# A change to a kernel

A Trainium2 kernel in raw Bass. Each change is traced through the code before it is run; then its result is given, and at the end why.

## The inputs

From the reference program:

~~~python
D_MODEL = 1024
BATCH = 1
SEQ = 512
DEPTH = 2
N_MIXERS = 2
EPS = 1e-6
BLOCK = 128
SWA_HEADS = 16
SWA_KV_HEADS = 2
SWA_HEAD_DIM = 64
WINDOW = 128
SWA_GROUP = SWA_HEADS // SWA_KV_HEADS
SWA_QKV_DIM = (SWA_HEADS + 2 * SWA_KV_HEADS) * SWA_HEAD_DIM
DIFF_HEADS = 8
DIFF_HEAD_DIM = 64
DIFF_QKV_DIM = 3 * DIFF_HEADS * 2 * DIFF_HEAD_DIM
D_FF = 2816
CONV_WIDTH = 3
N_A_LAYERS = (DEPTH + 1) // 2
N_B_LAYERS = DEPTH // 2
kernel_name = "hybrid_swa_sink_diffattn_alibi_convffn"
_drawn_inputs = setup_inputs
def setup_inputs(seed: int = 0) -> dict:
    key = jax.random.key(seed)
    ks = jax.random.split(key, 24)
    f32 = jnp.float32
    def nrm(k, shape, scale):
        return jax.random.normal(k, shape, f32) * scale
    def gain(k, shape):
        return 1.0 + 0.02 * jax.random.normal(k, shape, f32)
    return {
        "x": jax.random.normal(ks[0], (BATCH, SEQ, D_MODEL), f32),
        "mix_pre_g": gain(ks[1], (DEPTH, D_MODEL)),
        "mix_post_g": gain(ks[2], (DEPTH, D_MODEL)),
        "ffn_pre_g": gain(ks[3], (DEPTH, D_MODEL)),
        "ffn_post_g": gain(ks[4], (DEPTH, D_MODEL)),
        "swa_w_qkv": nrm(ks[5], (N_A_LAYERS, D_MODEL, SWA_QKV_DIM), D_MODEL ** -0.5),
        "swa_sinks": nrm(ks[6], (N_A_LAYERS, SWA_HEADS), 1.0),
        "swa_w_o": nrm(ks[7], (N_A_LAYERS, SWA_HEADS * SWA_HEAD_DIM, D_MODEL),
                        (SWA_HEADS * SWA_HEAD_DIM) ** -0.5),
        "diff_w_qkv": nrm(ks[8], (N_B_LAYERS, D_MODEL, DIFF_QKV_DIM), D_MODEL ** -0.5),
        "diff_lam_q1": nrm(ks[9], (N_B_LAYERS, DIFF_HEAD_DIM), 0.1),
        "diff_lam_k1": nrm(ks[10], (N_B_LAYERS, DIFF_HEAD_DIM), 0.1),
        "diff_lam_q2": nrm(ks[11], (N_B_LAYERS, DIFF_HEAD_DIM), 0.1),
        "diff_lam_k2": nrm(ks[12], (N_B_LAYERS, DIFF_HEAD_DIM), 0.1),
        "diff_subln_g": gain(ks[13], (N_B_LAYERS, 2 * DIFF_HEAD_DIM)),
        "diff_w_o": nrm(ks[14], (N_B_LAYERS, DIFF_HEADS * 2 * DIFF_HEAD_DIM, D_MODEL),
                         (DIFF_HEADS * 2 * DIFF_HEAD_DIM) ** -0.5),
        "ffn_w_up": nrm(ks[15], (DEPTH, D_MODEL, 2 * D_FF), D_MODEL ** -0.5),
        "ffn_conv_w": nrm(ks[16], (DEPTH, CONV_WIDTH, 2 * D_FF), CONV_WIDTH ** -0.5),
        "ffn_conv_b": nrm(ks[17], (DEPTH, 2 * D_FF), 0.01),
        "ffn_w_down": nrm(ks[18], (DEPTH, D_FF, D_MODEL), D_FF ** -0.5),
    }
def setup_inputs(seed=0):
    import zlib
    import numpy as np
    out = dict(_drawn_inputs(seed))
    spreads = {}
    factors = {'ffn_post_g': 3.284,
     'diff_lam_q1': 20.456,
     'diff_lam_k1': 49.253,
     'diff_subln_g': 40.024,
     'ffn_conv_b': 4.377,
     'diff_lam_q2': 8.0,
     'diff_lam_k2': 8.0}
    for name, (base, spread) in spreads.items():
        noise = np.random.default_rng([zlib.crc32(name.encode()), seed]).standard_normal(out[name].shape)
        drawn = base * np.exp(spread * noise) if base else spread * noise
        out[name] = __import__('jax').numpy.asarray(drawn.astype(out[name].dtype))
    for name, factor in factors.items():
        out[name] = (out[name] * factor).astype(out[name].dtype)
    return out
~~~

## The kernel

This version passes the check below. Parts that the changes do not touch are left out, as marked.

~~~python
import math
from contextlib import ExitStack
import concourse.bass as bass
from concourse import mybir
ALU = mybir.AluOpType
ACT = mybir.ActivationFunctionType
F32 = mybir.dt.float32
F32R = mybir.dt.float32r
P = 128
EPS = 1e-6
BANK = 512
HI, LO = 0, 1
RING = 4
MASKED = -1e37
FLT_MAX = 3.4028234663852886e38
def build(nc, x, mix_pre_g, mix_post_g, ffn_pre_g, ffn_post_g, swa_w_qkv, swa_sinks, swa_w_o,
          diff_w_qkv, diff_lam_q1, diff_lam_k1, diff_lam_q2, diff_lam_k2, diff_subln_g, diff_w_o,
          ffn_w_up, ffn_conv_w, ffn_conv_b, ffn_w_down, out):
    _, S, D = x.shape
    KD = D // P
    TT = S // P
    DH = 64
    SWA_H = swa_sinks.shape[1]
    SWA_G = 2
    DIFF_H = D // (2 * DH)
    FF = ffn_w_down.shape[1]
    KF = FF // P
    TAPS = ffn_conv_w.shape[1]
    STEPS = SWA_H // SWA_G
# ... lines 30 to 33 left out
    WIN = 128
    units = []
    def stage_units(n):
        first = len(units)
        units.extend([None] * n)
        return first
    U_QKV = [0, 0]
    U_WO, U_UP, U_DOWN = [0, 0], [0, 0], [0, 0]
    U_QKV[0] = stage_units(2 + STEPS)
    U_WO[0] = stage_units(KD)
    U_UP[0] = stage_units(2 * KF)
    U_DOWN[0] = stage_units(KF)
    U_V1 = stage_units(8)
    U_QKV[1] = stage_units(2 * DIFF_H)
    U_WO[1] = stage_units(KD)
    U_UP[1] = stage_units(2 * KF)
    U_DOWN[1] = stage_units(KF)
# ... lines 51 to 65 left out
    x_v = x[0].rearrange("(m p) d -> m p d", p=P)
    out_v = out[0].rearrange("(m p) d -> m p d", p=P)
    with ExitStack() as ctx:
        top = [(nc.sbuf_base + 31) // 32 * 32]
        def place(name, cols, dt, at=None):
            off = top[0] if at is None else at
            t = nc.alloc_sbuf_tensor_at(name, [P, cols], dt, offset=off)
            if at is None:
                top[0] += cols * 4
            return t, off + cols * 4
# ... lines 76 to 79 left out
        small_t, _ = place("small", 896, F32)
        region = top[0]
        actT_t, region_end = place("actT", 2 * KF * S, F32R, at=region)
        oT_t, e = place("oT", 2 * KD * S, F32R, at=region)
# ... lines 84 to 91 stand in the diff
        prod_t, e = place("gated", 2 * S, F32, at=e)
        rows_t, e = place("conv_rows", 2 * (TAPS + 1) * P, F32, at=attn - 4 * 4 * 2 * UCOLS)
        lamv_t, e = place("lambda_vectors", 4 * DH, F32, at=e)
        k0_t, e = place("kT0", S, F32, at=attn)
        v0_t, e = place("v0", S, F32, at=e)
        vT0_t, e = place("vT0", S, F32, at=e)
        q0_t, e = place("qT0", S, F32, at=e)
        p0_t, e = place("probs0", 8 * 2 * WIN, F32, at=e)
# ... lines 100 to 106 stand in the diff
        k1_t, e = place("kT1", S, F32, at=e)
        CW = P * TT * (TT + 1) // 2
        p1_t, e = place("probs1", 2 * CW, F32, at=e)
        at1_t, e = place("probsT1", CW, F32, at=e)
        on1_t, e = place("o1", S, F32, at=e)
        oc1_t, e = place("o1_clamped", S, F32, at=e)
        bias1_t, e = place("alibi1", S, F32, at=e)
        assert e <= nc.sbuf_usable_end, (e, nc.sbuf_usable_end)
        hT = hT_t[:, :].rearrange("p (s k t) -> p s k t", s=2, k=KD)
        w_ring = w_ring_t[:, :].rearrange("p (r s n) -> p r s n", r=RING, s=2)
# ... lines 117 to 122 stand in the diff
        prod = prod_t[:, :].rearrange("p (b t) -> p b t", b=2)
        conv_rows = rows_t[0:2 * KF, :].rearrange("c (l w p) -> c l w p", l=2, p=P)
        lamv = lamv_t[:, :].rearrange("p (a d) -> p a d", a=4)
        probs0 = p0_t[:, :].rearrange("p (g n w) -> p g n w", g=2, n=TT)
        probsT0 = at0_t[:, :].rearrange("p (b q) -> p b q", q=P)
        alibi0 = bias0_t[:, :].rearrange("p (b g w) -> p b g w", b=2, g=2)
# ... lines 129 to 132 left out
        cut = [0]
# ... lines 134 to 138 left out
        ident = small(P)
        conv_c = small(2 * (TAPS + 1) * 2 * KF).rearrange("p (l w c) -> p l w c", l=2, w=TAPS + 1)
        sinks = small(SWA_H)
        neg_sinks = small(SWA_H)
        subln = small(1)
# ... lines 144 to 149 left out
        ss_y = small(2 * TT)
        ms_y = small(TT)
        r_y = small(TT)
        ss_x = small(TT)
        ms_x = small(TT)
        r_x = small(TT)
# ... lines 156 to 167 left out
        ps_t = ctx.enter_context(nc.psum_tensor("ps", [P, 8 * BANK], F32))
        ps = ps_t[:, :].rearrange("p (b n) -> p b n", b=8)
        U_BANK, S_BANK, T_BANK, O_BANK = 0, 2, 5, 7
        NS, NT = 3, 2
        def sem(name):
            return ctx.enter_context(nc.semaphore(name))
        x_landed = [sem(f"x_landed{m}") for m in range(TT)]
        small_landed = sem("small_landed")
# ... lines 176 to 180 left out
        w_lo = sem("w_lo")
# ... lines 182 to 188 left out
        y_sq = sem("y_sq")
        y_ms = sem("y_ms")
        y_rs = sem("y_rs")
        y_gained = sem("y_gained")
        x_new = sem("x_new")
        x_sq = sem("x_sq")
        x_ms = sem("x_ms")
        x_rs = sem("x_rs")
        x_scaled = sem("x_scaled")
        x_turned = sem("x_turned")
        h_hi = sem("h_hi")
        h_lo = sem("h_lo")
        qk_out = sem("qk_out")
# ... lines 202 to 204 left out
        scored = sem("scored")
# ... lines 206 to 214 left out
        pv_done = sem("pv_done")
# ... lines 216 to 225 left out
        conv_done = sem("conv_done")
# ... lines 227 to 229 left out
        act_lo = sem("act_lo")
        NORMS = 5
        QK0 = [0, 2 + STEPS]
        BLOCKS = [
            [[(0, 0), (0, 1)], [(1, 0), (1, 1)], [(0, 2), (0, 3)], [(1, 2), (1, 3)]],
            [[(0, 0), (0, 1)], [(1, 0), (1, 1)], [(0, 2)], [(1, 2)], [(0, 3)], [(1, 3)]],
        ]
# ... lines 237 to 245 left out
        TURNS = [
# ... lines 247 to 249 left out
        NGRP = [math.ceil(len(t) / 4) for t in TURNS]
# ... lines 251 to 261 left out
        def tiles_before(s):
            return TT * s
        def y_before(s):
            return TT * (s - 1)
# ... lines 266 to 270 left out
        def wait_product(eng, s, m):
            if m < TT - 1:
                eng.wait_ge(y_ready, (TT - 1) * (s - 1) + m + 1)
            else:
# ... lines 275 to 290 stand in the diff
        @block.sync
        def _(sp):
            def free_raw(u):
                if u >= RING:
                    sp.wait_ge(w_lo, u - RING + 1)
            def load(u, dst, src):
                sp.dma_start(dst, src).then_inc(raw_landed[u % RING], 16)
            def whole(u, shape_k=KD):
                return raw[:, u % RING, :].rearrange("p (k n) -> p k n", k=shape_k)
            def load_gains(s):
                if s > 0:
                    sp.dma_start(gpost_t[:, :], post_gain(s).broadcast_to([P, D])).then_inc(gain_post_landed, 16)
                if s < NORMS - 1:
                    sp.dma_start(gpre_t[:, :], pre_gain(s).broadcast_to([P, D])).then_inc(gain_pre_landed, 16)
            def load_qkv0(c):
                u = U_QKV[0] + c
                free_raw(u)
                if c < 2:
                    col = SWA_H * DH + c * P
                    load(u, whole(u), qkv0_v[:, :, col:col + P])
                else:
# ... lines 312 to 322 stand in the diff
                u = U_WO[0] + k
                free_raw(u)
                for g in range(SWA_G):
                    load(u, raw[g * DH:(g + 1) * DH, u % RING, :], wo0_v[g, k])
# ... lines 327 to 360 left out
            for m in range(TT):
                sp.wait_ge(x_new, y_before(NORMS - 1) + m + 1)
                sp.dma_start(out_v[m], xr[:, m, :]).then_inc(out_stored, 16)
            sp.wait_ge(out_stored, 16 * TT)
        @block.gpsimd
        def _(pool):
# ... lines 367 to 375 left out
            def rms_factor(sums_in, other, plus_eps, factor, ready, at, step, done, count):
                pool.wait_ge(ready, at)
                nc.gpsimd.tensor_scalar(plus_eps, sums_in, EPS, other, ALU.add, ALU.add).then_inc(step, 1)
# ... lines 379 to 390 stand in the diff
            for b in range(2):
                for g in range(2):
                    t = alibi0[:, b, g, :]
# ... lines 394 to 399 left out
                    nc.gpsimd.affine_select(out=t, in_=t, compare_op=ALU.is_ge, fill=MASKED, base=-1,
                                            pattern=[[1, 2 * WIN]], channel_multiplier=-1).then_inc(alibi_made, 1)
            for i in range(STEPS - 2):
                pool.wait_ge(scored, 8 * (i + 1))
# ... lines 404 to 443 left out
        def w_parts(u):
            if held_aside(u):
                return wo_aside[:, (u - U_WO[0 if u < U_V1 else 1]) % 4, :, :]
            return w_ring[:, ring_index[u] % RING, :, :]
        def free_w(eng, u):
            if not held_aside(u) and ring_index[u] >= RING:
# ... lines 450 to 490 stand in the diff
                                     y_banks(m).rearrange("p (k t) -> p k t", k=KD), ACT.Copy).then_inc(h_hi, 1)
            def norm_tail(s, next_unit=None):
                act_does = {"y": branch_square, "x": x_square, "h": hT_hi}
                for what, n in tail_plan(s, next_unit):
                    if what == "s":
# ... lines 496 to 507 stand in the diff
                    a = probs_of(l, m, n)
                    c = m * TT + n
                    nc.scalar.activation(a, a, ACT.Exp, bias=neg_max[:, c:c + 1], scale=-1.0,
                                         accum_out=sums[:, c:c + 1]).then_inc(exps, 1)
            def oT_hi_part(l, i):
                act.wait_ge(o_turned, STEPS * l + i + 1)
                if l == 0:
                    ins = nc.scalar.activation(oT[:, HI, i, :], ps[:, O_BANK, :], ACT.Copy)
# ... lines 516 to 524 stand in the diff
                    nc.scalar.activation(dst[:, 4 * g:b, :].rearrange("p b q -> p (b q)"),
# ... lines 526 to 536 stand in the diff
                exp_blocks(0, i)
                if i:
                    act.wait_ge(denoms, i)
                for g in range(SWA_G):
                    head = g * STEPS + i
                    nc.scalar.activation(sink_exps[:, g * TT:(g + 1) * TT], neg_max[:, g * TT:(g + 1) * TT],
                                         ACT.Exp, bias=sinks[:, head:head + 1], scale=1.0).then_inc(sink_exp, 1)
                if i + 1 == STEPS:
                    for u in range(U_WO[0] + 4, U_WO[0] + KD):
# ... lines 546 to 554 stand in the diff
            def ffn(l):
                def unit_step(it, j, first):
                    c, val = j // 2, j % 2
                    act.wait_ge(unit_used, it * 4 + (U_UP[l] + j + 1))
# ... lines 559 to 563 left out
                    nc.scalar.activation(conv[:, c, val, :], ps[:, j, :], ACT.Identity,
                                         bias=bias[:, bass.ds(it * 2 + col, 1)],
                                         scale=w_last[:, bass.ds(it * 2 + col, 1)]).then_inc(conv_first, 1)
                def gelu(it, c):
                    act.wait_ge(conv_done, it * 4 + (2 * KF * l + 2 * c + 1))
# ... lines 569 to 595 left out
            for c in range(8):
                split_hi(U_V1 + c + 4)
                if c % 4 == 3:
                    act.wait_ge(unit_used, U_V1 + c + 1)
                    for m in range(TT):
                        nc.scalar.activation(v1[:, m, (c // 4) * BANK:(c // 4 + 1) * BANK],
                                             ps[:, c // 4 * 4 + m, :], ACT.Copy).then_inc(v_out, 1)
            uq = U_QKV[1]
# ... lines 604 to 607 left out
            def o_squares(h):
                act.wait_ge(o_clamped, h + 1)
                if h:
                    act.wait_ge(o_norm_step, 5 * h)
                for n in range(TT):
# ... lines 613 to 634 stand in the diff
            ffn(1)
            norm_tail(4)
        @block.vector
        def _(dve):
            def split_lo(u):
                dve.wait_ge(w_hi, u + 1)
                p = w_parts(u)
# ... lines 642 to 663 stand in the diff
                if m == 0:
                    dve.wait_ge(gain_pre_landed, 16 * (s + 1))
                if s == 0:
# ... lines 667 to 676 stand in the diff
                cols = slice(m * P, (m + 1) * P)
                nc.vector.tensor_tensor(hT[:, LO, :, cols], y_banks(m).rearrange("p (k t) -> p k t", k=KD),
                                        hT[:, HI, :, cols].bitcast(F32), ALU.subtract).then_inc(h_lo, 1)
# ... lines 680 to 711 left out
            def oT_lo_part(l, i):
                dve.wait_ge(oT_hi, STEPS * l + i + 1)
                hi = oT[:, HI, i, :].bitcast(F32)
                if l == 0:
                    ins = nc.vector.tensor_tensor(oT[:, LO, i, :], ps[:, O_BANK, :], hi, ALU.subtract)
                else:
                    ins = nc.vector.scalar_tensor_tensor(out=oT[:, LO, i, :], in0=ps[:, O_BANK, :], scalar=sub_gain,
                                                         in1=hi, op0=ALU.mult, op1=ALU.subtract)
                ins.then_inc(oT_lo, 1)
# ... lines 721 to 737 left out
            nc.vector.tensor_copy(v0_t[:, :], ps[:, O_BANK, :]).then_inc(v_out, 1)
# ... lines 739 to 743 left out
            def output0(i):
                dve.wait_ge(recip, i + 1)
                dve.wait_ge(pv_done, i + 1)
                if i:
                    dve.wait_ge(o_turned, i)
                nc.vector.tensor_tensor(
                    on0_t[:, :].rearrange("p (n g d) -> p n g d", n=TT, g=SWA_G),
                    ps[:, O_BANK, :].rearrange("p (n g d) -> p n g d", n=TT, g=SWA_G),
# ... lines 752 to 762 stand in the diff
                    dve.wait_ge(recip, i)
                nc.vector.tensor_tensor(denom, sums, sink_exps, ALU.add).then_inc(denoms, 1)
                dve.wait_ge(denoms, i + 1)
# ... lines 766 to 776 stand in the diff
                def taps(it, j):
                    c, val = j // 2, j % 2
# ... lines 779 to 828 left out
            uq = U_QKV[1]
            split_lo(uq + 4)
            split_lo(uq + 5)
            def clamp(h):
                dve.wait_ge(pv_done, STEPS + h + 1)
                if h:
                    dve.wait_ge(o_sq, 4 * h)
                nc.vector.tensor_scalar(oc1_t[:, :], ps[:, O_BANK, :], 1.9e19, -1.9e19, ALU.min, ALU.max).then_inc(o_clamped, 1)
            def output1(h):
                dve.wait_ge(o_norm_step, 5 * (h + 1))
                if h:
                    dve.wait_ge(o_turned, STEPS + h)
                nc.vector.tensor_tensor(
# ... lines 842 to 850 stand in the diff
                nc.vector.reciprocal(recips, sums).then_inc(recip, 1)
# ... lines 852 to 859 stand in the diff
                    nc.vector.scalar_tensor_tensor(out=a, in0=probs_of(1, 1, n), scalar=lam_recips[:, n:n + 1],
# ... lines 861 to 872 stand in the diff
            norm_tail(3, U_UP[1])
            ffn(1)
            norm_tail(4)
        @block.tensor
        def _(pe):
            def three_passes(dst, w_of, a_of, first, last, weights_stay):
                for n, (ws, as_) in enumerate(((HI, HI), (HI, LO), (LO, HI))):
                    stay, move = (w_of(ws), a_of(as_)) if weights_stay else (a_of(ws), w_of(as_))
                    mm = nc.tensor.matmul(dst, stay, move, start=first and n == 0, stop=last and n == 2)
                return mm
# ... lines 883 to 889 stand in the diff
                for half in range(2):
                    pe.wait_ge(h_lo, tiles_before(s) + 2 * half + 2)
                    for c in range(n):
                        u, p = first + c, w_parts(first + c)
                        pe.wait_ge(w_lo, u + 1)
                        t = slice(half * half_cols, (half + 1) * half_cols)
                        for k in range(KD):
                            mm = three_passes(ps[:, banks[c], t], lambda w: p[:, w, k * P:(k + 1) * P],
                                              lambda a: hT[:, a, k, t], k == 0, k == KD - 1, True)
                        if half:
                            mm.then_inc(unit_used, 1)
                        else:
                            for m in turns[c]:
                                turn_x(s, m)
            def unit_product(u, bank, between={}):
                p = w_parts(u)
                for k in range(KD):
                    if k in between:
                        between[k]()
                    mm = three_passes(ps[:, bank, :], lambda s, k=k: p[:, s, k * P:(k + 1) * P],
                                      lambda s, k=k: hT[:, s, k, :], k == 0, k == KD - 1, True)
                mm.then_inc(unit_used, 1)
            def qk_unit(l, j, between={}):
                u = U_QKV[l] + j
                pe.wait_ge(w_lo, u + 1)
# ... lines 915 to 924 stand in the diff
                    for w, (m, n) in enumerate(blocks):
                        lo, hi = score_cols(l, blocks, w)
                        j, _ = keys_of(l, n)
                        r = slice(m * DH, (m + 1) * DH)
# ... lines 929 to 936 stand in the diff
                    for b, (m, n, j) in enumerate(TURNS[l][4 * g:4 * g + 4]):
                        if l == 0:
                            pe.wait_ge(exps, 8 * i + (4 if n < 2 else 8))
                        else:
                            pe.wait_ge(mixed, 4 * i + n + 1)
                        a = j - keys_of(l, n)[0]
# ... lines 943 to 953 stand in the diff
                            b = turned[(m, n, j)]
                            pe.wait_ge(t_taken, T0[l] + NGRP[l] * i + b // 4 + 1)
                            if l == 0:
                                dst = ps[:, O_BANK, n * P + m * DH:n * P + (m + 1) * DH]
                                lhs, rhs = probsT0[:, b, :], v0[:, j, m * DH:(m + 1) * DH]
                            else:
# ... lines 960 to 966 stand in the diff
                for n in range(TT):
                    mm = nc.tensor.transpose(ps[:, O_BANK, n * P:(n + 1) * P], src[:, n * P:(n + 1) * P], ident)
                mm.then_inc(o_turned, 1)
            def token_rows(m, k, u, acts, ks, release):
                p = w_parts(u)
                for half in range(2):
                    mm = three_passes(ps[:, 2 * m + half, :], lambda s: p[:, s, half * BANK:(half + 1) * BANK],
                                      lambda s: acts[:, s, k, m * P:(m + 1) * P], k == 0, k == ks - 1, False)
                if release:
                    mm.then_inc(unit_used, 1)
                if k == ks - 1 and not release:
                    mm.then_inc(y_ready, 1)
            def w_o_chunk(l, m, k):
                pe.wait_ge(w_lo, U_WO[l] + k + 1)
                pe.wait_ge(oT_lo, STEPS * l + k + 1)
                token_rows(m, k, U_WO[l] + k, oT, KD, m == TT - 1)
# ... lines 983 to 1057 stand in the diff
                for tiles in (((0, 1), (2, 3)) if half == 0 else ((0, 1, 2, 3),)):
                    pe.wait_ge(h_lo, tiles_before(2) + tiles[-1] + 1)
                    for c in range(4):
                        u = U_V1 + 4 * half + c
                        pe.wait_ge(w_lo, u + 1)
                        p = w_parts(u)
                        for kk in range(2):
                            k = 2 * c + kk
                            for m in tiles:
                                mm = three_passes(ps[:, 4 * half + m, :], lambda w: p[:, w, kk * BANK:(kk + 1) * BANK],
                                                  lambda a: hT[:, a, k, m * P:(m + 1) * P], k == 0, k == KD - 1, False)
                        if tiles[-1] == TT - 1:
                            mm.then_inc(unit_used, 1)
                        elif c in (0, 2):
                            turn_x(2, 2 + c // 2)
            pe.wait_ge(v_out, 1 + 4)
# ... lines 1074 to 1086 stand in the diff
        'diff_lam_q1', 'diff_lam_k1', 'diff_lam_q2', 'diff_lam_k2', 'diff_subln_g', 'diff_w_o', 'ffn_w_up',
        'ffn_conv_w', 'ffn_conv_b', 'ffn_w_down']
# ... lines 1089 to 1103 left out
~~~

## The check

Each version is built for the chip and then run in the instruction-level simulator with its race detector on. The run must end, and the outputs must be finite and agree with the reference within bounds. A version can fail by a data race, a semaphore race, a deadlock, NaN or inf, wrong values, a read of memory that it has not written, or a refusal by the build. The simulator fills memory that was never written with NaN and refuses most reads of bytes that still belong to an earlier tile.

## Change 1, to the kernel above

~~~diff
--- before.py
+++ after.py
@@ -84,8 +84,7 @@
         wo_aside_t, attn = place("wo_aside", 4 * 2 * UCOLS, F32R, at=e)
         gpost_t, e = place("gain_post", D, F32, at=region_end)
         gpre_t, e = place("gain_pre", D, F32, at=e)
-        yg_t, e = place("branch", D, F32, at=e)
-        xs_t, e = place("x_scaled", D, F32, at=e)
+        xs_t, e = place("x_scaled", 2 * D, F32, at=e)
         junk_t, e = place("squares", D, F32, at=e)
         assert e <= nc.sbuf_usable_end, (e, nc.sbuf_usable_end)
         conv_t, e = place("conv", 2 * 2 * S, F32, at=region_end)
@@ -100,7 +99,7 @@
         at0_t, e = place("probsT0", 14 * P, F32, at=e)
         on0_t, e = place("o0", S, F32, at=e)
         assert e <= region_end + 4 * D
-        bias0_t, e = place("alibi0", 4 * 2 * WIN, F32, at=region_end + 8 * D)
+        bias0_t, e = place("alibi0", 4 * 2 * WIN, F32, at=region_end + 16 * D)
         assert e <= nc.sbuf_usable_end
         v1_t, e = place("v1", TT * D, F32, at=attn)
         q1_t, e = place("qT1", S, F32, at=e)
@@ -117,6 +116,7 @@
         wo_aside = wo_aside_t[:, :].rearrange("p (r s n) -> p r s n", r=4, s=2)
         raw = raw_t[:, :].rearrange("p (r n) -> p r n", r=RING)
         xr = x_t[:, :].rearrange("p (m d) -> p m d", m=TT)
+        xs = xs_t[:, :].rearrange("p (b d) -> p b d", b=2)
         actT = actT_t[:, :].rearrange("p (s k t) -> p s k t", s=2, k=KF)
         oT = oT_t[:, :].rearrange("p (s k t) -> p s k t", s=2, k=KD)
         conv = conv_t[:, :].rearrange("p (b s t) -> p b s t", b=2, s=2)
@@ -275,16 +275,15 @@
                 last = U_WO if s % 2 else U_DOWN
                 eng.wait_ge(unit_used, last[(s - 1) // 2] + (KD if s % 2 else KF))
         def tail_plan(s, next_unit):
-            y, n, x, h = "ynxh"
-            u = [("s", next_unit + c) for c in range(4)] if next_unit is not None else []
             if s == 0:
-                return [(x, 0), (x, 1), (h, 0), u[0], (x, 2), (h, 1), u[1], (x, 3), (h, 2), (h, 3), u[2], u[3]]
-            plan = [(y, 0), (n, 0), (x, 0), (y, 1), (n, 1), (h, 0), (x, 1), (y, 2), (n, 2), (h, 1), (x, 2)]
-            if s == NORMS - 1:
-                return [step for m in range(TT) for step in ((y, m), (n, m))]
-            if s % 2:
-                return plan[:10] + [(x, 2)] + u[:2] + [(h, 2)] + u[2:] + [(y, 3), (n, 3), (x, 3), (h, 3)]
-            return plan + [u[0], (y, 3), u[1], (n, 3), u[2], (x, 3), (h, 2), u[3], (h, 3)]
+                plan = "x0 x1 h0 s0 h1 x2 s1 x3 h2 s2 h3 s3"
+            elif s == NORMS - 1:
+                plan = "y0 n0 y1 n1 y2 n2 y3 n3"
+            elif s % 2:
+                plan = "y0 y1 n0 n1 x0 x1 h0 h1 y2 s0 n2 s1 x2 s2 h2 y3 s3 n3 x3 h3"
+            else:
+                plan = "y0 n0 x0 y1 n1 h0 y2 x1 n2 s0 h1 s1 x2 y3 s2 n3 s3 h2 x3 h3"
+            return [(what, int(m) + (next_unit if what == "s" else 0)) for what, m in map(tuple, plan.split())]
         def y_banks(m):
             return ps_t[:, 2 * m * BANK:(2 * m + 2) * BANK]
         block = ctx.enter_context(nc.Block())
@@ -312,11 +311,21 @@
                     for g in range(SWA_G):
                         col = (g * STEPS + c - 2) * DH
                         load(u, whole(u)[:, :, g * DH:(g + 1) * DH], qkv0_v[:, :, col:col + DH])
-            for m in range(TT):
+            sp.dma_start(xr[:, 0, :], x_v[0]).then_inc(x_landed[0], 16)
+            load_gains(0)
+            for m in range(1, TT):
                 sp.dma_start(xr[:, m, :], x_v[m]).then_inc(x_landed[m], 16)
-                if m == 0:
-                    load_gains(0)
-                load_qkv0(m)
+                load_qkv0(m - 1)
+            load_qkv0(TT - 1)
+            sp.dma_start(sinks, swa_sinks[0:1, :].broadcast_to([P, SWA_H])).then_inc(small_landed, 16)
+            for a, v in enumerate((diff_lam_q1, diff_lam_k1, diff_lam_q2, diff_lam_k2)):
+                sp.dma_start(lamv[:, a, :], v[0:1, :].broadcast_to([P, DH])).then_inc(small_landed, 16)
+            sp.dma_start(subln, diff_subln_g.rearrange("a p -> p a")).then_inc(small_landed, 16)
+            for i in range(2):
+                sp.dma_start(conv_rows[:, i, 0:TAPS, :],
+                              ffn_conv_w[i].rearrange("w (c p) -> c w p", p=P)).then_inc(small_landed, 16)
+                sp.dma_start(conv_rows[:, i, TAPS, :],
+                              ffn_conv_b[i].rearrange("(c p) -> c p", p=P)).then_inc(small_landed, 16)
             for c in range(TT, 2 + STEPS):
                 load_qkv0(c)
             for k in range(KD):
@@ -379,12 +388,12 @@
                 pool.wait_ge(step, count)
                 nc.gpsimd.tensor_tensor(factor, plus_eps, minus_half[:, 0:1], ALU.pow).then_inc(done, 1)
             def norm_factors(s):
-                for m in range(TT):
-                    if s > 0:
+                for what, m in tail_plan(s, 0):
+                    if what == "y":
                         n = y_before(s) + m + 1
                         rms_factor(ss_y[:, 2 * m:2 * m + 1], ss_y[:, 2 * m + 1:2 * m + 2], ms_y[:, m:m + 1], r_y[:, m:m + 1],
                                    y_sq, 2 * n, y_ms, y_rs, n)
-                    if s < NORMS - 1:
+                    if what == "x":
                         n = tiles_before(s) + m + 1
                         rms_factor(ss_x[:, m:m + 1], 0.0, ms_x[:, m:m + 1], r_x[:, m:m + 1], x_sq, n, x_ms, x_rs, n)
             norm_factors(0)
@@ -450,41 +459,27 @@
                 eng.wait_ge(unit_used, ring_units[ring_index[u] - RING] + 1)
         @block.scalar
         def _(act):
-            act.dma_start(sinks, swa_sinks[0:1, :].broadcast_to([P, SWA_H])).then_inc(small_landed, 16)
-            for a, v in enumerate((diff_lam_q1, diff_lam_k1, diff_lam_q2, diff_lam_k2)):
-                act.dma_start(lamv[:, a, :], v[0:1, :].broadcast_to([P, DH])).then_inc(small_landed, 16)
-            act.dma_start(subln, diff_subln_g.rearrange("a p -> p a")).then_inc(small_landed, 16)
-            for i in range(2):
-                act.dma_start(conv_rows[:, i, 0:TAPS, :],
-                              ffn_conv_w[i].rearrange("w (c p) -> c w p", p=P)).then_inc(small_landed, 16)
-                act.dma_start(conv_rows[:, i, TAPS, :],
-                              ffn_conv_b[i].rearrange("(c p) -> c p", p=P)).then_inc(small_landed, 16)
             def split_hi(u):
                 act.wait_ge(raw_landed[u % RING], landed(u))
                 free_w(act, u)
                 nc.scalar.activation(w_parts(u)[:, HI, :], raw[:, u % RING, :], ACT.Copy).then_inc(w_hi, 1)
+            last_square = [None]
+            def square(src, cols, total, done, count):
+                if last_square[0]:
+                    act.wait_ge(*last_square[0])
+                nc.scalar.activation(junk_t[:, cols], src, ACT.Square, scale=D ** -0.5, accum_out=total).then_inc(done, 1)
+                last_square[0] = (done, count)
             def branch_square(s, m):
                 wait_product(act, s, m)
-                if m:
-                    act.wait_ge(x_sq if s < NORMS - 1 else y_sq,
-                                tiles_before(s) + m if s < NORMS - 1 else 2 * (y_before(s) + m))
                 for half in range(2):
-                    if half:
-                        act.wait_ge(y_gained, 2 * (y_before(s) + m) + 1)
-                        act.wait_ge(y_sq, 2 * (y_before(s) + m) + 1)
-                    nc.scalar.activation(junk_t[:, half * BANK:(half + 1) * BANK], ps[:, 2 * m + half, :], ACT.Square,
-                                         scale=D ** -0.5,
-                                         accum_out=ss_y[:, 2 * m + half:2 * m + half + 1]).then_inc(y_sq, 1)
+                    square(ps[:, 2 * m + half, :], slice(half * BANK, (half + 1) * BANK),
+                           ss_y[:, 2 * m + half:2 * m + half + 1], y_sq, 2 * (y_before(s) + m) + half + 1)
             def x_square(s, m):
                 if s == 0:
                     act.wait_ge(x_landed[m], 16)
-                    if m:
-                        act.wait_ge(x_sq, m)
                 else:
-                    act.wait_ge(y_sq, 2 * (y_before(s) + m) + 2)
                     act.wait_ge(x_new, y_before(s) + m + 1)
-                nc.scalar.activation(junk_t[:, :], xr[:, m, :], ACT.Square, scale=D ** -0.5,
-                                     accum_out=ss_x[:, m:m + 1]).then_inc(x_sq, 1)
+                square(xr[:, m, :], slice(0, D), ss_x[:, m:m + 1], x_sq, tiles_before(s) + m + 1)
             def hT_hi(s, m):
                 act.wait_ge(x_turned, tiles_before(s) + m + 1)
                 nc.scalar.activation(hT[:, HI, :, m * P:(m + 1) * P],
@@ -496,12 +491,13 @@
                         split_hi(n)
                     elif what in act_does:
                         act_does[what](s, n)
-            def copy_out(l, j, u, dst):
+            def copy_out(l, j, u, dst, bank=None):
                 act.wait_ge(unit_used, u + 1)
-                nc.scalar.activation(dst, ps[:, U_BANK + j % 2, :], ACT.Copy).then_inc(qk_out, 1)
-            def exp_blocks(l, i):
+                src = ps[:, U_BANK + j % 2 if bank is None else bank, :]
+                nc.scalar.activation(dst, src, ACT.Copy).then_inc(qk_out, 1)
+            def exp_blocks(l, i, first=0, last=8):
                 order = [b for bank in BLOCKS[l] for b in bank]
-                for e, (m, n) in enumerate(order):
+                for e, (m, n) in list(enumerate(order))[first:last]:
                     act.wait_ge(scored, 8 * (STEPS * l + i) + e + 1)
                     if e == 0 and l + i > 0:
                         act.wait_ge(recip, STEPS * l + i)
@@ -516,9 +512,9 @@
                 else:
                     ins = nc.scalar.activation(oT[:, HI, i, :], ps[:, O_BANK, :], ACT.Identity, bias=0.0, scale=sub_gain)
                 ins.then_inc(oT_hi, 1)
-            def probsT_out(l, i):
+            def probsT_out(l, i, groups):
                 dst = probsT0 if l == 0 else probsT1
-                for g in range(NGRP[l]):
+                for g in groups:
                     n = T0[l] + NGRP[l] * i + g
                     act.wait_ge(t_ready, n + 1)
                     b = min(4 * g + 4, len(TURNS[l]))
@@ -526,11 +522,10 @@
                                          ps[:, T_BANK + n % NT, 0:(b - 4 * g) * P], ACT.Copy).then_inc(t_taken, 1)
             norm_tail(0, 0)
             copy_out(0, 0, U_QKV[0], k0_t[:, :])
-            split_hi(4)
             copy_out(0, 1, U_QKV[0] + 1, vT0_t[:, :])
-            split_hi(5)
-            copy_out(0, 2, U_QKV[0] + 2, q0_t[:, :])
-            split_hi(6)
+            copy_out(0, 2, U_QKV[0] + 2, q0_t[:, :], bank=2)
+            for u in (4, 5, 6):
+                split_hi(u)
             act.wait_ge(lam_step, 2)
             nc.scalar.activation(lam_exps, lam_sums, ACT.Exp).then_inc(lam_exp, 1)
             for i in range(STEPS):
@@ -546,9 +541,10 @@
                         split_hi(u)
                 if i:
                     oT_hi_part(0, i - 1)
+                probsT_out(0, i, (0, 1))
                 if i + 1 < STEPS:
                     copy_out(0, 3 + i, U_QKV[0] + 3 + i, q0_t[:, :])
-                probsT_out(0, i)
+                probsT_out(0, i, (2, 3))
                 if i + 1 < STEPS:
                     split_hi(7 + i)
             oT_hi_part(0, STEPS - 1)
@@ -613,22 +609,23 @@
                     a = oc1_t[:, n * P:(n + 1) * P]
                     nc.scalar.activation(a, a, ACT.Square, scale=1.0 / 16, accum_out=ss_o[:, n:n + 1]).then_inc(o_sq, 1)
             for h in range(DIFF_H):
-                exp_blocks(1, h)
                 if h:
                     o_squares(h - 1)
+                exp_blocks(1, h)
                 if h + 1 < DIFF_H:
                     copy_out(1, 2 * h + 2, uq + 2 * h + 2, q1_t[:, :])
                     split_hi(uq + 6 + 2 * h)
                     if h:
                         oT_hi_part(1, h - 1)
+                    probsT_out(1, h, (0, 1))
                     copy_out(1, 2 * h + 3, uq + 2 * h + 3, k1_t[:, :])
+                    probsT_out(1, h, (2,))
+                    split_hi(uq + 7 + 2 * h)
                 else:
                     for u in range(U_WO[1] + 4, U_WO[1] + KD):
                         split_hi(u)
                     oT_hi_part(1, h - 1)
-                probsT_out(1, h)
-                if h + 1 < DIFF_H:
-                    split_hi(uq + 7 + 2 * h)
+                    probsT_out(1, h, (0, 1, 2))
             o_squares(DIFF_H - 1)
             oT_hi_part(1, DIFF_H - 1)
             norm_tail(3, U_UP[1])
@@ -642,22 +639,18 @@
                 nc.vector.tensor_tensor(p[:, LO, :], raw[:, u % RING, :], p[:, HI, :].bitcast(F32),
                                         ALU.subtract).then_inc(w_lo, 1)
             def branch_gain(s, m):
-                wait_product(dve, s, m)
                 if m == 0:
                     dve.wait_ge(gain_post_landed, 16 * s)
-                else:
-                    dve.wait_ge(x_new, y_before(s) + m)
-                for half in (1, 0):
-                    if half == 0:
-                        dve.wait_ge(y_sq, 2 * (y_before(s) + m) + 1)
-                    cols = slice(half * BANK, (half + 1) * BANK)
-                    nc.vector.tensor_tensor(yg_t[:, cols], ps[:, 2 * m + half, :], gpost_t[:, cols],
+                for half in range(2):
+                    dve.wait_ge(y_sq, 2 * (y_before(s) + m) + half + 1)
+                    y = ps[:, 2 * m + half, :]
+                    nc.vector.tensor_tensor(y, y, gpost_t[:, half * BANK:(half + 1) * BANK],
                                             ALU.mult).then_inc(y_gained, 1)
             def update_x(s, m):
                 n = y_before(s) + m + 1
                 dve.wait_ge(y_gained, 2 * n)
                 dve.wait_ge(y_rs, n)
-                nc.vector.scalar_tensor_tensor(out=xr[:, m, :], in0=yg_t[:, :], scalar=r_y[:, m:m + 1],
+                nc.vector.scalar_tensor_tensor(out=xr[:, m, :], in0=y_banks(m), scalar=r_y[:, m:m + 1],
                                                in1=xr[:, m, :], op0=ALU.mult, op1=ALU.add).then_inc(x_new, 1)
             def scale_x(s, m):
                 n = tiles_before(s) + m + 1
@@ -667,10 +660,10 @@
                     dve.wait_ge(x_landed[m], 16)
                 else:
                     dve.wait_ge(x_new, y_before(s) + m + 1)
-                if n > 1:
-                    dve.wait_ge(x_turned, n - 1)
+                if n > 2:
+                    dve.wait_ge(x_turned, n - 2)
                 dve.wait_ge(x_rs, n)
-                nc.vector.scalar_tensor_tensor(out=xs_t[:, :], in0=xr[:, m, :], scalar=r_x[:, m:m + 1],
+                nc.vector.scalar_tensor_tensor(out=xs[:, m % 2, :], in0=xr[:, m, :], scalar=r_x[:, m:m + 1],
                                                in1=gpre_t[:, :], op0=ALU.mult, op1=ALU.mult).then_inc(x_scaled, 1)
             def hT_lo(s, m):
                 dve.wait_ge(h_hi, tiles_before(s) + m + 1)
@@ -752,11 +745,11 @@
                     recips.rearrange("p (g n) -> p n g", g=SWA_G).unsqueeze(3).broadcast_to([P, TT, SWA_G, DH]),
                     ALU.mult).then_inc(o_ready, 1)
             for i in range(STEPS):
+                if i:
+                    output0(i - 1)
                 bias_scores(0, i)
                 if i:
-                    output0(i - 1)
-                if i + 1 < STEPS:
-                    split_lo(7 + i)
+                    split_lo(6 + i)
                 dve.wait_ge(exps, 8 * (i + 1))
                 dve.wait_ge(sink_exp, 2 * (i + 1))
                 if i:
@@ -766,11 +759,11 @@
                 if i:
                     dve.wait_ge(o_ready, i)
                 nc.vector.reciprocal(recips, denom).then_inc(recip, 1)
+                if i:
+                    oT_lo_part(0, i - 1)
                 if i + 1 == STEPS:
                     for u in range(U_WO[0] + 4, U_WO[0] + KD):
                         split_lo(u)
-                if i:
-                    oT_lo_part(0, i - 1)
             output0(STEPS - 1)
             oT_lo_part(0, STEPS - 1)
             def ffn(l):
@@ -842,9 +835,11 @@
                     on1_t[:, :].rearrange("p (n d) -> p n d", n=TT), ps[:, O_BANK, :].rearrange("p (n d) -> p n d", n=TT),
                     r_o.unsqueeze(2).broadcast_to([P, TT, P]), ALU.mult).then_inc(o_ready, 1)
             for h in range(DIFF_H):
+                if h:
+                    clamp(h - 1)
                 bias_scores(1, h)
                 if h:
-                    clamp(h - 1)
+                    split_lo(uq + 5 + 2 * h)
                 dve.wait_ge(exps, 8 * (STEPS + h + 1))
                 if h:
                     dve.wait_ge(mixed, 4 * h)
@@ -852,8 +847,6 @@
                 dve.wait_ge(recip, STEPS + h + 1)
                 nc.vector.tensor_scalar(lam_recips, recips[:, TT:2 * TT], neg_lam, None, ALU.mult).then_inc(lam_recip, 1)
                 dve.wait_ge(lam_recip, h + 1)
-                if h + 1 < DIFF_H:
-                    split_lo(uq + 6 + 2 * h)
                 for n in range(TT):
                     dve.wait_ge(map1_scaled, 4 * h + n + 1)
                     a = probs_of(1, 0, n)
@@ -861,12 +854,12 @@
                                                    in1=a, op0=ALU.mult, op1=ALU.add).then_inc(mixed, 1)
                 if h:
                     output1(h - 1)
-                    if h + 1 == DIFF_H:
-                        for u in range(U_WO[1] + 4, U_WO[1] + KD):
-                            split_lo(u)
                     oT_lo_part(1, h - 1)
                 if h + 1 < DIFF_H:
-                    split_lo(uq + 7 + 2 * h)
+                    split_lo(uq + 6 + 2 * h)
+                else:
+                    for u in range(U_WO[1] + 4, U_WO[1] + KD):
+                        split_lo(u)
             clamp(DIFF_H - 1)
             output1(DIFF_H - 1)
             oT_lo_part(1, DIFF_H - 1)
@@ -883,7 +876,7 @@
             def turn_x(s, m):
                 pe.wait_ge(x_scaled, tiles_before(s) + m + 1)
                 for k in range(KD):
-                    mm = nc.tensor.transpose(y_banks(m)[:, k * P:(k + 1) * P], xs_t[:, k * P:(k + 1) * P], ident)
+                    mm = nc.tensor.transpose(y_banks(m)[:, k * P:(k + 1) * P], xs[:, m % 2, k * P:(k + 1) * P], ident)
                 mm.then_inc(x_turned, 1)
             def first_units(s, first, n, banks, turns):
                 half_cols = S // 2
@@ -915,10 +908,10 @@
                 if j >= 2:
                     pe.wait_ge(qk_out, QK0[l] + j - 1)
                 unit_product(u, U_BANK + j % 2, between)
-            def scores(l, i):
+            def scores(l, i, first=0, last=None):
                 q, k = (q0_t, k0_t) if l == 0 else (q1_t, k1_t)
                 pe.wait_ge(qk_out, QK0[l] + (3 + i if l == 0 else 2 * i + 2))
-                for b, blocks in enumerate(BLOCKS[l]):
+                for b, blocks in list(enumerate(BLOCKS[l]))[first:last]:
                     n_bank = S0[l] + i * len(BLOCKS[l]) + b
                     if n_bank >= S0[l] + NS:
                         pe.wait_ge(scored, blocks_through(n_bank - NS + 1))
@@ -929,8 +922,8 @@
                         mm = nc.tensor.matmul(ps[:, S_BANK + n_bank % NS, lo:hi], q[r, n * P:(n + 1) * P],
                                               k[r, j * P:j * P + hi - lo], start=True, stop=True)
                     mm.then_inc(scores_ready, 1)
-            def turn_probs(l, i):
-                for g in range(NGRP[l]):
+            def turn_probs(l, i, groups):
+                for g in groups:
                     n_grp = T0[l] + NGRP[l] * i + g
                     if n_grp >= T0[l] + NT:
                         pe.wait_ge(t_taken, n_grp - NT + 1)
@@ -943,11 +936,11 @@
                         mm = nc.tensor.transpose(ps[:, T_BANK + n_grp % NT, b * P:(b + 1) * P],
                                                  probs_of(l, m, n, a, a + 1), ident)
                     mm.then_inc(t_ready, 1)
-            def probs_v(l, i):
-                if i:
+            def probs_v(l, i, tiles=range(TT)):
+                if i and tiles[0] == 0:
                     pe.wait_ge(oT_lo, STEPS * l + i)
                 turned = {t: b for b, t in enumerate(TURNS[l])}
-                for n in range(TT):
+                for n in tiles:
                     for m in range(SWA_G if l == 0 else 1):
                         j0, nj = keys_of(l, n)
                         for j in range(j0, j0 + nj):
@@ -960,7 +953,8 @@
                                 dst = ps[:, O_BANK, n * P:(n + 1) * P]
                                 lhs, rhs = probsT1[:, b, :], v1[:, j, i * P:(i + 1) * P]
                             mm = nc.tensor.matmul(dst, lhs, rhs, start=j == j0, stop=j == j0 + nj - 1)
-                mm.then_inc(pv_done, 1)
+                if tiles[-1] == TT - 1:
+                    mm.then_inc(pv_done, 1)
             def turn_o(l, i):
                 pe.wait_ge(o_ready, STEPS * l + i + 1)
                 src = on0_t if l == 0 else on1_t
@@ -983,75 +977,89 @@
             def last_step_and_w_o(l):
                 last = STEPS - 1
                 pe.wait_ge(qk_out, QK0[l] + (10 if l == 0 else 16))
-                for k in range(4):
-                    w_o_chunk(l, 0, k)
+                def chunks(m, ks):
+                    for k in ks:
+                        w_o_chunk(l, m, k)
+                for b in range(NS, len(BLOCKS[l])):
+                    chunks(0, (b - NS,))
+                    scores(l, last, b, b + 1)
+                done = len(BLOCKS[l]) - NS
+                chunks(0, range(done, 4))
                 turn_o(l, last - 1)
-                for k in range(4, 6):
-                    w_o_chunk(l, 0, k)
-                turn_probs(l, last)
-                w_o_chunk(l, 0, 6)
+                chunks(0, range(4, last - 1))
+                turn_probs(l, last, (0, 1))
+                chunks(0, (last - 1,))
+                pe.wait_ge(scored, 8 * STEPS * (l + 1))
+                turn_probs(l, last, range(2, NGRP[l]))
+                chunks(1, (0,))
                 probs_v(l, last)
-                pe.wait_ge(scored, 8 * STEPS * (l + 1))
-                for k in range(last):
-                    w_o_chunk(l, 1, k)
+                chunks(1, range(1, 3 if l == 0 else last - 1))
                 turn_o(l, last)
+                chunks(1, range(3 if l == 0 else last - 1, last))
                 pe.wait_ge(t_taken, T0[l] + NGRP[l] * STEPS)
-                for k in range(last):
-                    w_o_chunk(l, 2, k)
-                for m in range(3):
-                    w_o_chunk(l, m, last)
+                chunks(2, (0,))
+                chunks(0, (last,))
+                chunks(1, (last,))
+                chunks(2, range(1, KD))
                 s = 2 * l + 1
                 for k in range(KD):
                     w_o_chunk(l, 3, k)
-                    for at, m in ((4, 0), (6, 1)):
+                    for at, m in ((2, 0), (4, 1), (7, 2)):
                         if k == at:
                             turn_x(s, m)
             def ffn(l):
                 s = 2 * l + 1
-                first_units(s, U_UP[l], 4, [0, 1, 2, 3], [[2], [], [3], []])
+                first_units(s, U_UP[l], 4, [0, 1, 2, 3], [[], [], [3], []])
                 with pe.Fori(1, KF // 2) as it:
                     for j in range(4):
                         pe.wait_ge(w_lo, it * 4 + (U_UP[l] + j + 1))
                         pe.wait_ge(conv_done, it * 4 + (2 * KF * l + j - 3))
                         unit_product(U_UP[l] + j, j)
-                for k in range(KF - RING):
-                    u = U_DOWN[l] + k
-                    pe.wait_ge(w_lo, u + 1)
+                def down_chunk(k, tiles, release):
+                    pe.wait_ge(w_lo, U_DOWN[l] + k + 1)
                     pe.wait_ge(act_lo, KF * l + k + 1)
-                    for m in (2, 3, 0, 1):
-                        if k == 0 and m == 0:
-                            pe.wait_ge(conv_done, 2 * KF * (l + 1))
-                        token_rows(m, k, u, actT, KF, m == 1)
-                pe.wait_ge(w_lo, U_DOWN[l] + KF)
-                pe.wait_ge(act_lo, KF * (l + 1))
+                    for m in tiles:
+                        token_rows(m, k, U_DOWN[l] + k, actT, KF, release and m == tiles[-1])
+                for k in range(2):
+                    down_chunk(k, (2, 3), False)
+                pe.wait_ge(conv_done, 2 * KF * (l + 1))
+                for k in range(2):
+                    down_chunk(k, (0, 1), True)
+                for k in range(2, KF - RING):
+                    down_chunk(k, range(TT), True)
                 for m in range(TT):
                     for n, k in enumerate(range(KF - RING, KF)):
-                        token_rows(m, k, U_DOWN[l] + k, actT, KF, m == TT - 1)
-                        if l == 0 and n == 1 and m >= 2:
-                            turn_x(2, m - 2)
+                        down_chunk(k, (m,), m == TT - 1)
+                        if l == 0 and n == 1 and m in (1, 2):
+                            turn_x(2, m - 1)
             pe.wait_ge(const_made, 3)
             turn_x(0, 0)
             turn_x(0, 1)
-            first_units(0, 0, 2, [0, 1], [[2], [3]])
+            first_units(0, 0, 3, [0, 1, 2], [[2], [3], []])
             pe.wait_ge(small_landed, 16 * 10)
             for i in range(2):
                 for w in range(TAPS + 1):
                     c = (i * (TAPS + 1) + w) * 2 * KF
                     mm = nc.tensor.transpose(ps[:, O_BANK, c:c + 2 * KF], conv_rows[:, i, w, :], ident[0:2 * KF, 0:2 * KF])
             mm.then_inc(rows_turned, 1)
-            qk_unit(0, 2)
             pe.wait_ge(qk_out, 2)
             pe.wait_ge(conv_c_ready, 1)
             for j in range(TT):
                 mm = nc.tensor.transpose(ps[:, O_BANK, j * P:(j + 1) * P], vT0_t[:, j * P:(j + 1) * P], ident)
             mm.then_inc(v_turned, 1)
-            scores(0, 0)
+            scores(0, 0, 0, NS)
             pe.wait_ge(v_out, 1)
             for i in range(STEPS - 1):
-                qk_unit(0, 3 + i, {KD - 2: lambda: turn_o(0, i - 1)} if i else {})
-                turn_probs(0, i)
-                scores(0, i + 1)
-                probs_v(0, i)
+                between = {1: lambda: scores(0, i, NS), 5: lambda: turn_probs(0, i, (0,)),
+                           7: lambda: turn_probs(0, i, (1,))}
+                if i:
+                    between[3] = lambda: turn_o(0, i - 1)
+                qk_unit(0, 3 + i, between)
+                turn_probs(0, i, (2,))
+                probs_v(0, i, (0, 1))
+                turn_probs(0, i, (3,))
+                probs_v(0, i, (2, 3))
+                scores(0, i + 1, 0, NS)
             last_step_and_w_o(0)
             ffn(0)
             for half in range(2):
@@ -1074,13 +1082,17 @@
             qk_unit(1, 0)
             qk_unit(1, 1)
             pe.wait_ge(v_out, 1 + 8)
-            scores(1, 0)
+            scores(1, 0, 0, NS)
             for h in range(DIFF_H - 1):
-                qk_unit(1, 2 * h + 2)
-                qk_unit(1, 2 * h + 3, {KD // 2: lambda: turn_o(1, h - 1)} if h else {})
-                turn_probs(1, h)
-                scores(1, h + 1)
+                qk_unit(1, 2 * h + 2, {1: lambda: scores(1, h, 3, 4), 2: lambda: scores(1, h, 4, 5),
+                                       3: lambda: scores(1, h, 5, 6)})
+                between = {4: lambda: turn_probs(1, h, (0,)), 6: lambda: turn_probs(1, h, (1,))}
+                if h:
+                    between[2] = lambda: turn_o(1, h - 1)
+                qk_unit(1, 2 * h + 3, between)
+                turn_probs(1, h, (2,))
                 probs_v(1, h)
+                scores(1, h + 1, 0, NS)
             last_step_and_w_o(1)
             ffn(1)
 _INS = ['x', 'mix_pre_g', 'mix_post_g', 'ffn_pre_g', 'ffn_post_g', 'swa_w_qkv', 'swa_sinks', 'swa_w_o', 'diff_w_qkv',
~~~

### Trace

1. Hunks in order.
   - Layout: `yg_t` goes, `xs_t` doubles to 2*D, and `alibi0` moves from +8D to +16D.
   - `tail_plan`: new step orders as strings.
   - Sync queue: x and unit loads reordered, and the ten small loads moved here from the scalar queue.
   - Pool: `norm_factors` follows the plan.
   - ACT: `square` with `last_square`, `copy_out` with a bank, `probsT_out` by groups, new order in both attention loops.
   - DVE: gain in place in PSUM, `scale_x` into `xs[:, m % 2]`, clamps, outputs and splits moved.
   - PE: three first units in stage 0, scores and turns by group inside units, new `last_step_and_w_o`, new down-projection order and new `turn_x` points.

2. Layout, in bytes from region_end with D=1024: gpost 0, gpre 4096, xs 8192 to 16384, junk 16384 to 20480. Does `alibi0` (4096 bytes) at 16384 collide with junk? Pool runs `norm_factors(0)` first, whose last x step waits `x_sq` 4, so all four stage-0 squares have completed. The next junk write is `branch_square(1, 0)`, which follows `y_ready`; before that PE passed `pe.wait_ge(scored, 8 * STEPS * (l + 1))`, so the bias reads are over. `gated` (8192 to 12288) now lies over xs slot 0. The last stage-1 read of that slot is `turn_x(1, 2)` at k=7 of the W_O loop, before any up unit. No overlap in time shows there.

3. Small loads: sinks 1, lambdas 4, subln 1, conv rows 4, ten in all, and PE waits `16 * 10`. The total is only met when every load is complete. `lamv` and `conv_rows` keep their producers' semaphore.

4. In-place gain. ACT squares bank 2m+half and posts `y_sq`; DVE waits `2 * (y_before(s) + m) + half + 1` and then writes that same bank. For half 0 DVE writes bank 2m while ACT reads bank 2m+1, which are different banks, so by the Trainium skill's PSUM page there is no collision. DVE writes fp32, a legal 4-byte dtype. `update_x` has one PSUM tensor input, `y_banks(m)`, and one SBUF input, which is also legal. It waits `y_gained` 2n.

5. xs slots: tile n waits `x_turned` n-2, and TT=4 is even, so slot m%2 alternates across stages as well. Stage 0: x2 waits x_turned 1 (tile 0, slot 0) and x3 waits 2. Matched.

6. Stage 0 units: banks 0, 1, 2 are written after `h_lo` 2, which frees banks 0 to 3. `turn_x(0, 2)` takes banks 4 and 5, `turn_x(0, 3)` takes 6 and 7. `copy_out(..., bank=2)` posts `qk_out` 3 and `scores(0, 0, 0, NS)` waits 3 before writing bank 2. Unit 3 goes to bank 1 after `qk_out` 2. Good.

7. Layer 0 loop, i=1. PE runs unit 4: score bank 3 at k=1, `turn_o(0, 0)` at k=3, groups 0 and 1 at k=5 and 7. DVE runs `output0(0)` (pv_done 1), `bias_scores`, `split_lo(7)`, then waits exps 16. ACT exps, `oT_hi_part(0, 0)`, groups 0 and 1, then copies unit 4. Each wait points at something issued earlier on the other queue. Unit splits: ACT 7 to 13 over i=0..6, DVE 7 to 13 over i=1..7, so the last trip reaches w_lo 14 before it waits for exps. The load of unit 17 needs exactly w_lo 14. No cycle. The order of `TURNS` is left out; with either n-major or m-major order, tiles 0 and 1 need groups 0 to 2 only, all turned by then.

8. Layer 1 loop: ACT splits 6+2h and 7+2h; DVE splits 5+2h and 6+2h. Unit 2h+3 is split by the end of trip h-1, before PE needs it in trip h. `turn_o(1, h - 1)` needs DVE's `output1(h - 1)`, which needs exps of trip h, whose last scores were issued in unit 2h+2. Closed.

9. W_O for stage 1: `turn_x(1, 0)` at k=2, `turn_x(1, 1)` at k=4, `turn_x(1, 2)` after k=7. The plan is `y0 y1 n0 n1 x0 x1 h0 h1 y2 s0 n2 s1 x2`. Tiles 0 and 1 need `y_ready` 1 and 2, posted before the m=3 loop begins. s0 and s1 need units 10 and 11 released, at k=0 and k=1. The `turn_x(1, 2)` wait comes after k=7, so its predecessors can run. h1 needs tile 1 turned at k=4, before y2. y3 waits for unit_used 18, posted at k=7. No cycle.

10. Now the same test for stage 2, after FFN 0. PE's last part is:
   `for m in range(TT): for n, k in enumerate(range(KF - RING, KF)): down_chunk(...)` with `if l == 0 and n == 1 and m in (1, 2): turn_x(2, m - 1)`.
   KF=22, so k runs 18, 19, 20, 21 and n==1 is k=19. `token_rows` posts `y_ready` only at `k == ks - 1`, i.e. k=21. Stage 1 left `y_ready` at 3.
   - m=0: k=18..21, y_ready 4.
   - m=1: k=18, 19, then `turn_x(2, 0)`, which waits x_scaled 9. The plan begins `y0 n0 x0`; y0 needs y_ready 4, which is there. x0 completes and PE goes on; y_ready becomes 5.
   - m=2: k=18, 19, then `turn_x(2, 1)`, which waits `x_scaled` at tiles_before(2)+2 = 10, that is, for scale_x(2, 1).

11. Who posts x_scaled 10? The even-stage plan reads `y0 n0 x0 y1 n1 h0 y2 x1 n2 ...`. ACT runs y1 (y_ready 5) and h0 (x_turned 9), then y2: `branch_square(2, 2)` calls `wait_product`, which waits `y_ready >= (TT - 1) * (2 - 1) + 2 + 1` = 6. Value 6 comes from m=2, k=21, behind the blocked `turn_x(2, 1)` in PE's stream. x1 stands after y2 in ACT's program, so `x_sq` 10 is not posted, Pool gives no `x_rs` 10, and `scale_x(2, 1)` cannot start.

12. Could another path release it? `square` for x1 is reached only after y2 on the same in-order queue. Pool follows the same plan and sits at y2 as well. The DVE step table is left out, but `scale_x` waits `x_rs` 10 in any case. `y_ready` has no other printed increment, and the matmuls of m=2 at k=20 and 21 are issued after the turn. In the old code x1 preceded y2, and `turn_x(2, 1)` stood in m=3, after y_ready 6; both slacks are gone. The ring is PE → DVE/Pool → ACT → PE.

13. Remaining places, briefly. The two-chunk start of the down product holds banks 4 to 7 for tiles 2 and 3, then waits `conv_done` before banks 0 to 3; release comes with m=1, in unit order. Split placement for the down units is partly left out, but needs no release earlier than before. Stages 3 and 4 lie behind the stall.

14. Weighing: layout, PSUM and counter changes close on printed waits. The stage-2 ring is independent of timing, because each wait is in program order on its queue, and it comes before any output is stored. Forecast: the run stops in the down projection of layer 0, with PE at `turn_x(2, 1)` waiting x_scaled 10 and ACT at `y_ready` 6.

Verdict before the run: it deadlocks (chance of passing: 3 in 100).

### Result

The version deadlocked.

~~~text
DeadlockException: Deadlock detected!
simulate(): machine quiescent with 33 timeline(s) still parked — deadlock:
  core 0 I-1390: parked on SemWait { wait: SyncWait { sync_type: semaphore, id: 120, ant_name: Some("y_ready"), wait_mode: sem_ge_imm, wait_value: Some(6), wait_reg: None }, receive_overhead_ns: 4 }
  core 0 I-249: parked on SemWait { wait: SyncWait { sync_type: semaphore, id: 113, ant_name: Some("w_lo"), wait_mode: sem_ge_imm, wait_value: Some(85), wait_reg: None }, receive_overhead_ns: 0 }
  core 0 I-2667: parked on SemWait { wait: SyncWait { sync_type: semaphore, id: 121, ant_name: Some("y_sq"), wait_mode: sem_ge_imm, wait_value: Some(13), wait_reg: None }, receive_overhead_ns: 7 }
  core 0 I-540: parked on SemWait { wait: SyncWait { sync_type: semaphore, id: 121, ant_name: Some("y_sq"), wait_mode: sem_ge_imm, wait_value: Some(14), wait_reg: None }, receive_overhead_ns: 35 }
[cut]
~~~

## Trying a fix

Steps 10 to 12 found this ring: ACT is parked on `y_ready` 6, DVE on `y_sq` 13, Pool on `y_sq` 14, sync on `w_lo` 85; PE's line is cut. The plan must put x1 before y2, which keeps the new early `turn_x(2, 1)`.

~~~diff
--- before.py
+++ after.py
@@ -283,5 +283,5 @@
                 plan = "y0 y1 n0 n1 x0 x1 h0 h1 y2 s0 n2 s1 x2 s2 h2 y3 s3 n3 x3 h3"
             else:
-                plan = "y0 n0 x0 y1 n1 h0 y2 x1 n2 s0 h1 s1 x2 y3 s2 n3 s3 h2 x3 h3"
+                plan = "y0 n0 x0 y1 n1 h0 x1 y2 n2 s0 h1 s1 x2 y3 s2 n3 s3 h2 x3 h3"
             return [(what, int(m) + (next_unit if what == "s" else 0)) for what, m in map(tuple, plan.split())]
         def y_banks(m):
~~~

x1 now needs only `x_new` 6, reached through `y_ready` 5, so `x_scaled` 10 lets PE post `y_ready` 6. Later splits s0 and s1 wait for units released in m=3, with no turn in the way, and `turn_x(2, 3)` follows s2. No semaphore total or address moves. The remaining risk is layer 1, never reached by the failed run: its reordered attention, overlapping buffers and left-out waits; its printed waits close. Chance of passing: 82 in 100.

The patched version passed the check.

The passing run confirms that the stage-2 ring is gone and that layer 1 closes under the check; the patched version was not run on a chip. The patch cures the fault and keeps every early turn, restoring only the old x1-before-y2 order. "needs only `x_new` 6" omits h0, earlier on ACT, which needs `x_turned` 9, the wait of `square` for the previous square (`y_sq` 12), and DVE's wait for `x_rs` 10. That s0 and s1 wait for m=3 releases rests on left-out lines.

## Why change 1 failed

The deciding rule is program order: each engine's waits are met in the order of its stream, so a blocked wait also holds back every later instruction of that stream, including the increment that another engine needs. Before the change the x1 square stood ahead of y2 on ACT, and `turn_x(2, 1)` stood one pass later on PE. The same waits would hang a chip (not run there).

The trace in hindsight. The forecast was right, and steps 10 to 12 decided it. The DVE park also settles what step 12 left open because the DVE step table is not printed: DVE had reached y2 without getting past it.

Step 9's "s0 and s1 need units 10 and 11 released" rests on the left-out `held_aside` and `ring_index` lines. Step 7 argued over two possible orders of the partly hidden `TURNS`, and step 13 passed over hidden split lines. The patched version, differing in the stage-2 plan alone, shows that those places do not fail the check.

To carry over. When a wait is moved earlier in an engine's stream, or the step order of an engine that supplies it is changed, list for that wait every step ahead of its supplier on each in-order stream, and check that none needs, directly or through another engine, an increment the waiting engine issues later.
